# A change to a kernel

A Trainium2 kernel in raw Bass. Each change is traced through the code before it is run; then its result is given, and at the end why.

## The inputs

From the reference program:

~~~python
D_MODEL = 1024
BATCH = 1
SEQ = 512
DEPTH = 2
GRID_W = 64
CTX_LEN = 256
N_MIXERS = 2
RMS_EPS = 1e-6
RW_HEAD = 64
RW_WIDTH = D_MODEL
RW_HEADS = RW_WIDTH // RW_HEAD
W_LORA = 64
A_LORA = 64
RW_IN_COLS = 4 * RW_WIDTH + 2 * (W_LORA + A_LORA)
RW_MIX_COLS = 3 * RW_WIDTH + 2 * (W_LORA + A_LORA)
GN_EPS = 64e-5
DA_HEADS = 8
DA_HEAD = 64
DA_VHEAD = 2 * DA_HEAD
DA_QW = DA_HEADS * 2 * DA_HEAD
DA_VW = DA_HEADS * DA_VHEAD
DA_GW = DA_VW
DA_IN_COLS = 2 * DA_QW + DA_VW + DA_GW
SUBLN_EPS = 1e-5
ROPE_THETA = 10000.0
ROPE_FREQS = DA_HEAD // 4
Q_BLOCK = 128
N_A = (DEPTH + 1) // 2
N_B = DEPTH // 2
HEAD_DIM = 64
N_HEADS_MOBA = 6
N_HEADS_DIL = 6
N_HEADS_MEM = 4
D_MOBA = N_HEADS_MOBA * HEAD_DIM
D_DIL = N_HEADS_DIL * HEAD_DIM
D_MEM = N_HEADS_MEM * HEAD_DIM
D_MIX = D_MOBA + D_DIL + D_MEM
D_IN = 4 * D_MOBA + 4 * D_DIL + 2 * D_MEM
N_MEM = 256
MOBA_BLOCK = 256
MOBA_TOPK = 3
MOBA_Q_CHUNK = 32
DIL_PATTERNS = ((128, 1), (512, 4), (2048, 16))
EPS = 1e-6
def setup_inputs(seed=0):
    out = dict(first_inputs(seed))
    for name, value in second_inputs(seed + 1).items():
        if name != "x":
            out[name + "_2"] = value
    return out
def setup_inputs(seed=0):
    import zlib
    import numpy as np
    out = dict(_drawn_inputs(seed))
    spreads = {}
    factors = {'norm_g': 6.221,
     'rw_w2': 8.0,
     'rw_a0': 7.242,
     'rw_a2': 7.408,
     'rw_gn_g': 45.395,
     'rw_gn_b': 42.481,
     'da_qn': 8.0,
     'da_kn': 8.0,
     'da_lam': 8.0,
     'da_subln': 64.0,
     'mem_2': 2.775,
     'norm_g_2': 8.0,
     'mem_norm_g_2': 25.204,
     'qk_g_2': 8.0}
    for name, (base, spread) in spreads.items():
        noise = np.random.default_rng([zlib.crc32(name.encode()), seed]).standard_normal(out[name].shape)
        drawn = base * np.exp(spread * noise) if base else spread * noise
        out[name] = jnp.asarray(drawn.astype(out[name].dtype))
    for name, factor in factors.items():
        out[name] = (out[name] * factor).astype(out[name].dtype)
    return out
~~~

## The kernel

This version passes the check below. Parts that the changes do not touch are left out, as marked.

~~~python
from contextlib import ExitStack
import math
import numpy as np
import concourse.bass as bass
from concourse import mybir
ALU = mybir.AluOpType
ACT = mybir.ActivationFunctionType
F32 = mybir.dt.float32
F32R = mybir.dt.float32r
AX = mybir.AxisListType
NCTX, NLAT, NT = 256, 512, 768
NEG = -1.0e30
DECAY = math.exp(-0.5)
LAM_INIT = 0.8 - 0.6 * math.exp(-0.3)
NSLOT = 4
PCOLS = {}
_n = 0
for _name, _w in (("cs", 16), ("ada_b", 48), ("norm_g", 16), ("mu", 26), ("kk", 8), ("ka", 8), ("rk", 8),
                  ("gn_g", 8), ("gn_b", 8), ("a0", 16), ("qn", 1), ("kn", 1), ("subln", 1), ("ng2", 16),
                  ("mng2", 16), ("qkg", 12), ("lam", 256)):
    PCOLS[_name] = (_n, _w)
    _n += _w
NPAR = _n
CCOLS = {}
# ... lines 25 to 28 left out
NCON = _n
RCOLS = {"tri": (0, 512), "msk": (512, 512), "lvl": (1024, 2 * 6 * 128)}
NRC = 1024 + 1536
ACOLS = {"rot1": (0, 128), "rot2": (128, 128), "cos1": (256, 768), "sin1": (1024, 768)}
NAC = 1792
BCOLS = {"rot2": (0, 128), "cos2": (128, 512), "sin2": (640, 512), "mw1": (1152, 512), "mw2": (1664, 512)}
NBC = 2176
# ... lines 36 to 89 left out
class Prog:
    def __init__(self, nc, ctx):
        self.nc, self.ctx = nc, ctx
        self.q = {e: [] for e in ("pe", "act", "dve", "pool", "sp")}
        self.sem = {e: ctx.enter_context(nc.semaphore("s_" + e)) for e in self.q}
        self.n = {e: 0 for e in self.q}
        self.seen = {e: {} for e in self.q}
        self.slots = {}
    def wait(self, e, *toks):
        for t in toks:
            if t is None:
                continue
            if isinstance(t, list):
                self.wait(e, *t)
                continue
            s, v = t
            if self.seen[e].get(id(s), 0) < v:
                self.seen[e][id(s)] = v
                self.q[e].append(lambda eng, s=s, v=v: eng.wait_ge(s, v))
    def op(self, e, fn, *toks):
        self.wait(e, *toks)
        self.n[e] += 1
        s = self.sem[e]
        self.q[e].append(lambda eng: fn(eng).then_inc(s, 1))
        return (s, self.n[e])
    def quiet(self, e, fn, *toks):
        self.wait(e, *toks)
        self.q[e].append(fn)
    def dma(self, slot, dst, src, *toks, e="sp"):
        self.wait(e, *toks)
        if slot not in self.slots:
            self.slots[slot] = [self.ctx.enter_context(self.nc.semaphore("d_" + slot)), 0]
        r = self.slots[slot]
        r[1] += 16
        self.q[e].append(lambda eng, s=r[0]: eng.dma_start(dst, src).then_inc(s, 16))
        return (r[0], r[1])
    def last(self, e):
        return (self.sem[e], self.n[e]) if self.n[e] else None
    def final(self, toks):
        best = {}
        for s, v in toks:
            best[id(s)] = max(best.get(id(s), (s, 0)), (s, v), key=lambda t: t[1])
        return list(best.values())
    def play(self, e, eng):
        for f in self.q[e]:
            f(eng)
def build(nc, T):
    with ExitStack() as ctx:
        P = Prog(nc, ctx)
# ... lines 139 to 141 left out
        def _(e):
            P.play("sp", e)
        @block.gpsimd
        def _(e):
            P.play("pool", e)
        @block.scalar
        def _(e):
            P.play("act", e)
        @block.vector
        def _(e):
            P.play("dve", e)
        @block.tensor
        def _(e):
            P.play("pe", e)
def body(nc, ctx, P, T):
    def sb(c, name, cols):
        return c.enter_context(nc.sbuf_tensor(name, [128] + list(cols), F32))
    def pe(fn, *t):
        return P.op("pe", fn, *t)
    tables = [""]
    def act(out, in_, f, *t, scale=1.0, bias=0.0, accum=None):
        want = {ACT.Exp: "el", ACT.Ln: "el", ACT.Silu: "silu", ACT.Sigmoid: "sig", ACT.Tanh: "tanh"}.get(f)
        if want and want != tables[0]:
            tables[0] = want
            if want == "el":
                P.quiet("act", lambda e: e.preload_act_table_set("natural_log_exp_and_others"))
        if accum is None:
            return P.op("act", lambda e: e.activation(out, in_, f, bias=bias, scale=scale), *t)
        return P.op("act", lambda e: e.activation(out, in_, f, bias=bias, scale=scale, accum_out=accum), *t)
    def copy(e, out, in_, *t):
        if e == "act":
            return P.op("act", lambda g: g.activation(out, in_, ACT.Copy), *t)
        return P.op(e, lambda g: g.tensor_copy(out, in_), *t)
    def tt(e, out, a, b, o, *t):
        return P.op(e, lambda g: g.tensor_tensor(out, a, b, o), *t)
    def ts(e, out, a, s1, s2, o0, o1, *t):
        if o1 is None:
            return P.op(e, lambda g: g.tensor_scalar(out, a, s1, None, o0), *t)
        return P.op(e, lambda g: g.tensor_scalar(out, a, s1, s2, o0, o1), *t)
    def stt(out, a, s, b, o0, o1, *t):
        return P.op("dve", lambda g: g.scalar_tensor_tensor(out=out, in0=a, scalar=s, in1=b, op0=o0, op1=o1), *t)
    psum = ctx.enter_context(nc.psum_tensor("ps", [128, 8, 512], F32))
    bank_free = Banks()
    bank, bank2 = bank_free.take, bank_free.take2
    def mms(lst, *toks, skip=False):
        P.wait("pe", *toks)
        for k, (o, l, r, st, sp_) in enumerate(lst):
            f = lambda e, o=o, l=l, r=r, st=st, sp_=sp_: e.matmul(o, l, r, start=st, stop=sp_, skip_group_check=skip)
            if k == len(lst) - 1:
                return P.op("pe", f)
            P.quiet("pe", f)
# ... lines 193 to 196 left out
    P.t_in = [t_con, t_par]
    def C(name, a=0, n=None):
        o, w = CCOLS[name]
        return con[:, o + a:o + (w if n is None else a + n)]
    def Q(name, a=0, n=None):
        o, w = PCOLS[name]
        return par[:, o + a:o + (w if n is None else a + n)]
    ident, ones, blk = C("ident"), C("ones"), C("blk")
    EPS = {v: C("eps", k, 1) for k, v in enumerate((1e-6, 1e-5, 64e-5, 1e-12))}
    def transposes(lst, *toks):
        P.wait("pe", *toks)
        for k, (o, i) in enumerate(lst):
            f = lambda e, o=o, i=i: e.transpose(o, i, ident)
            if k == len(lst) - 1:
                return P.op("pe", f)
            P.quiet("pe", f)
    def sbr(c, name, cols):
        return c.enter_context(nc.sbuf_tensor(name, [128] + list(cols), F32R))
    def halves(out, src, eh, el, *toks):
        hi, lo = out
        t1 = copy(eh, hi, src, *toks)
        return [t1, tt(el, lo, src, hi.bitcast(F32), ALU.subtract, t1)]
    class Ring:
        def __init__(self, c, name, n, buf=None):
            self.buf, self.name, self.n, self.k = sb(c, name, [n, 8, 128]) if buf is None else buf, name, n, 0
            self.free = [[P.last(e) for e in ("pe", "act", "dve", "pool")]] * n
        def load(self, src):
            i = self.k % self.n
            self.k += 1
            return i, P.dma(f"{self.name}{i}", self.buf[:, i, :, :], src, self.free[i])
    class Halves:
        now = None
        def __init__(self, c, name, raw, n, plan, ahead=1, fill=True):
            self.raw, self.plan = Ring(c, name, raw), plan
            self.hi, self.lo = sbr(c, name + "h", [n, 8, 128]), sbr(c, name + "l", [n, 8, 128])
            self.n, self.ahead, self.k, self.made, self.loads, self.tok = n, ahead, 0, 0, [], {}
            self.free = [[P.last(e) for e in ("pe", "act", "dve", "pool")]] * n
            Halves.now = self
            if fill:
                self.fill()
        def fill(self):
            while len(self.loads) < min(len(self.plan), self.made + self.raw.n):
                self.loads.append(self.raw.load(self.plan[len(self.loads)]))
        def split(self, upto):
            while self.made < min(len(self.plan), upto):
                r, t = self.loads[self.made]
                i = self.made % self.n
                src = self.raw.buf[:, r, :, :]
                ts_ = halves((self.hi[:, i, :, :], self.lo[:, i, :, :]), src, "act", "pool", t, self.free[i])
                self.raw.free[r] = ts_
                self.tok[i] = ts_
                self.made += 1
                self.fill()
        def take(self):
            self.split(self.k + 1 + self.ahead)
            i = self.k % self.n
            self.k += 1
            return i, self.hi[:, i], self.lo[:, i], self.tok[i]
# ... lines 255 to 259 left out
    def modulation(layer, done, at):
        modc, AB = modcs[:, layer], ABs[:, layer]
        P.wait("pe", t_cs, t_con)
        ab = Q("ada_b", 24 * layer, 24).unsqueeze(2).to_broadcast([128, 24, 2])
        free = [None, None]
        out = []
        for c in range(6):
            R, mrow = at(c)
            i = bank()
            for kk in range(4):
                w, tw = R.load(T["ada"][layer, c, kk].rearrange("p a (b n) -> p (a b) n", b=4))
                rows = R.buf[:, w, :, :].rearrange("p (a b) n -> p a (b n)", a=2)
                t = mms([(psum[0:2, i, :], s0[:, 2 * kk + e, :], rows[:, e, :], kk + e == 0, kk + e == 4)
                         for e in range(2)], tw, bank_free[i])
                R.free[w] = t
                yield
            tr = copy("act", mrow[0:2, c % 2, :], psum[0:2, i, :], t, free[c % 2])
            bank_free[i] = [tr]
            yield
            i = bank()
            t = mms([(psum[:, i, 2 * m:2 * m + 2], mrow[0:2, c % 2, 128 * m:128 * m + 128], ident[0:2, 0:2], True, True)
                     for m in range(4)], tr, bank_free[i])
            free[c % 2] = t
            t1 = tt("dve", modc[:, 4 * c:4 * c + 4, :], psum[:, i, 0:8].rearrange("p (m s) -> p m s", s=2),
                    ab[:, 4 * c:4 * c + 4, :], ALU.add, t, t_par)
            bank_free[i] = [t1]
            out.append(t1)
        t2 = ts("dve", AB, modc[:, 8:16, :], 1.0, None, ALU.add, None, out)
        g = Q("norm_g", 8 * layer, 8).unsqueeze(2).to_broadcast([128, 8, 2])
        done[layer] = tt("dve", AB, AB, g, ALU.mult, t2)
    def rstd(src_sq, widths, R, lhs, eps, n, t_sq):
        out = []
        for (a, b) in widths:
            i = bank()
            t = mms([(psum[:, i, 0:b - a], lhs, src_sq[:, a:b], True, True)], t_sq, bank_free[i], t_con)
            out.append(rstd_of(i, R[:, a:b], src_sq[:, a:b], eps, n, t))
        return out
    def rstd_of(i, r, M, eps, n, t):
        m = psum[:, i, 0:r.shape[-1]]
        t1 = act(r, m, ACT.Ln, t, scale=1.0 / n, bias=EPS[eps])
        t2 = act(r, r, ACT.Exp, t1, scale=-0.5)
        t3 = ts("dve", M, m, 0.5 / n, 0.5 * eps, ALU.mult, ALU.add, t1)
        bank_free[i] = [t3]
        t4 = tt("pool", M, M, r, ALU.mult, t2, t3)
        t5 = tt("pool", M, M, r, ALU.mult, t4)
        return P.op("dve", lambda e: e.scalar_tensor_tensor(out=r, in0=M, scalar=1.5, in1=r, op0=ALU.subtract,
                                                            op1=ALU.mult, reverse0=True), t5)
    def spans(W):
        return [(0, 256), (256, 768)] if W == 768 else ([(0, 512)] if W == 512 else [(0, 256)])
    def normed(c, xT, W, tag, hT, A, B, streams, tk, n=3, free=None, own=False):
        hi, lo = hT
        rows = [sb(c, f"row{i}" + tag, [W]) for i in range(n)]
        R_ = sb(c, "R" + tag, [W])
        rfree = [None] * n
        banks = [(bank(), a, b) for a, b in spans(W)]
        tq = {}
        for k in range(9):
            if k < 8:
                tq[k] = act(rows[k % n][:, :], xT[:, k, :], ACT.Square, tk[k], rfree[k % n])
            if k:
                r = rows[(k - 1) % n]
                for i, a, b in banks:
                    t = mms([(psum[:, i, 0:b - a], ones, r[:, a:b], k == 1, k == 8)], tq[k - 1], t_con, bank_free[i])
                rfree[(k - 1) % n] = t
            if k < 8:
                yield
        tr = [rstd_of(i, R_[:, a:b], rows[-1][:, a:b], 1e-6, 1024.0, t) for i, a, b in banks]
        rfree = [[f, tr] for f in rfree]
        tb, th, out = {}, {}, []
        def place(k):
            return xT[:, k, :] if own else rows[k % n][:, :]
        def low(k):
            out.append(tt("pool" if k % 2 else "dve", lo[:, k, 0:W], place(k), hi[:, k, 0:W].bitcast(F32),
                          ALU.subtract, th[k], free))
            rfree[k % n] = out[-1]
        for k in range(10):
            if k < 8:
                r = place(k)
                tb[k] = [stt(r[:, a:b], xT[:, k, a:b], A(k, s), R_[:, a:b], ALU.mult, ALU.mult, tk["ab"],
                             tr if own else rfree[k % n], tk["out"][k] if "out" in tk else None)
                         for a, b, s in streams]
            if 0 < k < 9:
                th[k - 1] = copy("act", hi[:, k - 1, 0:W], place(k - 1), tb[k - 1], free)
            if k < 8 and B is not None:
                tb[k] = [act(r[:, a:b], r[:, a:b], ACT.Identity, t, bias=B(k, s))
                         for t, (a, b, s) in zip(tb[k], streams)]
            if k > 1:
                low(k - 2)
        tk["h"] = P.final(out)
    def product(hT, W, t_h, sink, o=0):
        hi, lo = hT
        Hv = Halves.now
        n, wh, wl, tw = Hv.take()
        last = []
        for a, b in spans(W):
            i = bank()
            P.wait("pe", tw, t_h, bank_free[i])
            z = psum[:, i, 0:b - a]
            lst = []
            for k in range(8):
                x, y = hi[:, k, o + a:o + b], lo[:, k, o + a:o + b]
                lst += [(z, wh[:, k, :], x, k == 0, False), (z, wh[:, k, :], y, False, False),
                        (z, wl[:, k, :], x, False, k == 7)]
            if b - a > 256:
                mms(lst[:12])
                yield
                lst = lst[12:]
            t = mms(lst)
            sink(i, a, b, t)
            Hv.free[n] = [t]
            yield
    def barrier():
        toks = [P.last(e) for e in ("pe", "act", "dve", "pool")]
        for e in P.q:
            P.wait(e, *toks)
    kit = Kit()
    kit.sb = sb
    kit.act = act
    kit.copy = copy
    kit.tt = tt
    kit.ts = ts
    kit.stt = stt
    kit.mms = mms
# ... lines 383 to 385 left out
    kit.bank_free = bank_free
# ... lines 387 to 398 left out
    kit.Halves = Halves
    kit.halves = halves
    kit.sbr = sbr
    kit.barrier = barrier
# ... lines 403 to 411 left out
class Banks:
    def __init__(self):
        self.free = [[] for _ in range(8)]
        self.order = list(range(8))
    def __getitem__(self, i):
        return self.free[i]
    def __setitem__(self, i, toks):
        self.free[i] = toks
        self.order.append(i)
    def take(self):
        return self.order.pop(0)
    def take2(self):
        for i in self.order:
            j = i ^ 1
            if j in self.order:
                self.order.remove(i)
                self.order.remove(j)
                return min(i, j)
        raise RuntimeError("no two banks side by side")
def pace(*gens):
    left = [[0, n, g] for g, n in gens]
    while left:
        x = min(left, key=lambda x: (x[0] + 1) / x[1])
        x[0] += 1
        try:
            next(x[2])
        except StopIteration:
            left.remove(x)
def weave(*gens):
    gens = list(gens)
    while gens:
        for g in list(gens):
            try:
                next(g)
            except StopIteration:
                gens.remove(g)
class Kit:
    pass
def time_mix(nc, P, T, g_):
    sb, act, copy, tt, ts, stt, mms, psum = g_.sb, g_.act, g_.copy, g_.tt, g_.ts, g_.stt, g_.mms, g_.psum
    bank, bank_free, C, Q = g_.bank, g_.bank_free, g_.C, g_.Q
    ident, blk, modc, AB = g_.ident, g_.blk, g_.modcs[:, 0], g_.ABs[:, 0]
    transposes, rstd, spans, product, barrier = g_.transposes, g_.rstd, g_.spans, g_.product, g_.barrier
    t_con, t_par = g_.t_con, g_.t_par
    A = lambda k, s: AB[:, k, s:s + 1]
    B = lambda k, s: modc[:, k, s:s + 1]
    c = ExitStack()
    hT = (g_.sbr(c, "hTh", [8, NT]), g_.sbr(c, "hTl", [8, NT]))
    plan = [T["rw_in"][32], T["rw_in"][33]]
    for gp in range(8):
        plan += [T["rw_in"][z + gp] for z in (8, 0, 16, 24)]
    hv = g_.Halves(c, "wa", 3, 2, plan, fill=False)
    cx = ExitStack()
    xT = sb(cx, "xT0", [8, NT])
    t_x = [P.dma(f"x{k}", xT[:, k, :], T["x"][:, k, :], e="act") for k in range(8)]
    mods = {}
    tk = dict(enumerate(t_x))
    nm = g_.normed(cx, xT, NT, "0", hT, A, B, [(0, 256, 1), (256, 768, 0)], tk, own=True)
    ring, mrow = g_.Ring(cx, "wm", 16), sb(cx, "mrow0", [2, 512])
    def sums():
        for k in range(8):
            next(nm)
            yield
    weave(g_.modulation(0, mods, lambda c: (ring, mrow)), sums())
    tk["ab"] = mods[0]
    hv.fill()
    hv.split(2)
    weave(nm)
    t_h = tk["h"]
    barrier()
    cx.close()
    lw2 = sb(c, "lw2", [4, 1024])
    w0b = sb(c, "w0b", [2, 1024])
    t_w2 = P.dma("lw2", lw2[:, :, :], T["lw2"])
    t_w0 = P.dma("w0b", w0b[:, :, :], T["w0b"])
    tl = sb(c, "tl", [NT])
# ... lines 488 to 509 left out
        def sink(b, a, e_, t):
            o = 1 if a == 0 else 2
            tp.append(copy("act", pad[:, a + o:e_ + o], psum[:, b, 0:e_ - a], t, t_zero, padfree[i]))
            bank_free[b] = [tp[-1]]
# ... lines 514 to 523 left out
    L_ = {}
# ... lines 525 to 531 left out
    M_ = {}
    def project(gp):
        u = gp % 2
        f = sfree[u]
        X = M_[gp] = {}
        yield from mix(8 + gp, kb[u], X, "k", f)
        yield from mix(gp, s7[u][:, 2, :], X, "r", f)
        yield from mix(16 + gp, s7[u][:, 4, :], X, "v", f)
        def sink(i, a, b, t):
            X["g"] = act(gbuf[u][:, 0, a:b], psum[:, i, 0:b - a], ACT.Silu, t, f)
            bank_free[i] = [X["g"]]
        yield from product(hT, NT, t_h, sink)
    def post(gp):
        u = gp % 2
        X = M_[gp]
        S7, k = s7[u], kb[u]
        sq, rr = sqb[u][:, 0, :], sqb[u][:, 1, :]
        col = Q("kk", gp, 1)
        t = ts("dve", S7[:, 3, :], k[:, :], col, None, ALU.mult, None, X["k"], sfree[u])
        tq = act(sq, S7[:, 3, :], ACT.Square, t, P.last("dve"), P.last("pool"))
        yield
        t = rstd(sq, spans(NT), rr, blk, 1e-12, 1.0, tq)
        t_kk = tt("dve", S7[:, 3, :], S7[:, 3, :], rr, ALU.mult, t)
        yield
        tb = {}
        for d in range(2):
            bd, kd = S7[:, 0 if d == 0 else 5, :], S7[:, 1 if d == 0 else 6, :]
            for a, b in spans(NT):
                i = bank()
                t = mms([(psum[:, i, 0:b - a], lw2[:, 2 + d, 128 * gp:128 * gp + 128], la[:, a:b], True, True)],
                        t_w2, t_la, bank_free[i])
                ta = act(bd[:, a:b], psum[:, i, 0:b - a], ACT.Sigmoid, t, sfree[u], bias=Q("a0", 8 * d + gp, 1))
                bank_free[i] = [ta]
            t = ts("dve", kd, bd, -1.0, Q("ka", gp, 1), ALU.add, ALU.mult, ta)
            t_kd = stt(kd, kd, 1.0, k[:, :], ALU.add, ALU.mult, t, X["k"])
            tb[d] = (t_kd, stt(bd, bd, -1.0, S7[:, 3, :], ALU.mult, ALU.mult, ta, t_kk))
            yield
        bon = sq
        t = tt("dve", bon, S7[:, 1, :], S7[:, 6, :], ALU.add, tb[0][0], tb[1][0])
        t = stt(bon, bon, Q("rk", gp, 1), S7[:, 2, :], ALU.mult, ALU.mult, t, X["r"])
        yield
        for a, b in spans(NT):
            i = bank()
            t1 = mms([(psum[:, i, 0:b - a], blk, bon[:, a:b], True, True)], t, bank_free[i])
            t1 = tt("dve", gbuf[u][:, 1, a:b], psum[:, i, 0:b - a], S7[:, 4, a:b], ALU.mult, t1, X["v"], sfree[u])
            bank_free[i] = [t1]
        w = [tb[0][1], tb[1][1], t1, X["g"], X["v"], X["r"]]
        td = []
        for n in range(6):
            td.append(P.dma(f"st{u}{n}", T["str"][gp, n], S7[:, :, 128 * n:128 * n + 128], *w, e="pool"))
        td.append(P.dma(f"sbg{u}", T["bg"][gp], gbuf[u][:, :, :], *w, e="pool"))
        sfree[u] = td + [t1, tb[0][1], tb[1][1]]
        stored.extend(td)
        yield
    nsg = [0]
    def decays():
        for d in range(2):
            for n in range(6):
                u = nsg[0] % 2
                nsg[0] += 1
                for z in range(2):
                    i = bank()
                    t = mms([(psum[:, i, :], tl[:, 128 * n:128 * n + 128], lw2[:, d, 512 * z:512 * z + 512],
                              True, True)], t_w2, t_tl, bank_free[i])
                    t = tt("dve", sgb[u][:, 512 * z:512 * z + 512], psum[:, i, :], w0b[:, d, 512 * z:512 * z + 512],
                           ALU.add, t, t_w0, sgfree[u])
                    bank_free[i] = [t]
                t = act(sgb[u][:, :], sgb[u][:, :], ACT.Sigmoid, t)
                t = P.dma(f"sgst{u}", T["sg"][d, n], sgb[u][:, :], t, e="pool")
                sgfree[u] = t
                stored.append(t)
                yield
    weave(project(0))
    dg = decays()
    for gp in range(8):
        if gp < 7:
            fill = [(dg, 12)] if gp == 1 else []
            pace((post(gp), 7), (project(gp + 1), 12), *fill)
        else:
            weave(post(gp))
    barrier()
    stored = P.final(stored)
    for e in P.q:
        P.wait(e, stored)
    c.close()
    c = ExitStack()
    rc = sb(c, "rc", [NRC])
    t_rc = P.dma("rc", rc[:, :], T["rc"])
    TRI = lambda d: rc[:, 256 * d:256 * d + 256]
    MSK = lambda d: rc[:, 512 + 256 * d:512 + 256 * d + 256]
    LVL = lambda d, l: rc[:, 1024 + (6 * d + l) * 128:1024 + (6 * d + l + 1) * 128]
    NL = 3
# ... lines 624 to 627 left out
    inv = c.enter_context(nc.sbuf_tensor("inv", [128, 2, 2048], F32R))
    idr = c.enter_context(nc.sbuf_tensor("idr", [128, 128], F32R))
    t_idr = copy("dve", idr[:, :], ident, t_con)
    S = sb(c, "S", [2, 2, 2, 128])
    keep = sb(c, "keep", [3, 2, 2560])
# ... lines 633 to 642 left out
    F_ = [0, 1, 2, 3, 4, 5]
    B_ = [1, 0, 5, 4, 3, 2]
# ... lines 645 to 655 left out
    def fetch(u):
# ... lines 657 to 659 left out
        X = X2[u] = {}
# ... lines 661 to 669 left out
    def prepare(u):
# ... lines 671 to 676 left out
        for d in range(2):
            X = x[d]
# ... lines 679 to 683 left out
            K_ = {nm: K2[z, nm, d] for nm in ("rho", "Lb", "Lk", "kt", "bt", "vt", "W1", "W2")}
            Pinv = at = tr[:, d, 0:256]
            AR = tr[:, d, 256:768].rearrange("p (q s t) -> p q s t", q=2, s=2)
            be, ka = tr[:, d, 768:1024], tr[:, d, 1024:1280]
            LKs = tr[:, d, 768:1280]
            LA = tr[:, d, 1280:1792]
# ... lines 690 to 753 left out
    def invert(u):
        x = X2[u]
        pw = [P.last("pe"), P.last("dve"), P.last("act"), P.last("pool")]
        for d in range(2):
            X = x[d]
# ... lines 759 to 767 left out
        for d in range(2):
            X = x[d]
# ... lines 770 to 775 left out
        for l in range(1, 6):
            for d in range(2):
                X = x[d]
# ... lines 779 to 786 left out
            for d in range(2):
                X = x[d]
# ... lines 789 to 801 left out
        for d in range(2):
            X = x[d]
# ... lines 804 to 816 left out
        for d in range(2):
            X = x[d]
# ... lines 819 to 824 left out
        for d in range(2):
            X = x[d]
# ... lines 827 to 839 left out
    def chain(u):
# ... lines 841 to 848 left out
        K_ = {(nm, d): K2[z, nm, d] for nm in ("rho", "Lb", "Lk", "kt", "bt", "vt", "W1", "W2") for d in range(2)}
        Ut = Ut2[:, u % 2]
        for s in range(2):
            half = (s, 1 - s)
            iu = bank()
            P.wait("pe", bank_free[iu])
            for d in range(2):
                r0 = 64 * half[d]
# ... lines 857 to 864 left out
            for d in range(2):
                r0 = 64 * half[d]
                if s == 0:
                    x[d]["io"] = bank()
                    P.wait("pe", bank_free[x[d]["io"]])
                io = x[d]["io"]
                x[d]["t_os"] = mms([(psum[:, io, 256 * s + 64 * p:256 * s + 64 * p + 64], S[:, d, s_cur[d], p, :],
# ... lines 872 to 898 left out
        for d in range(2):
            X = x[d]
            i = bank()
            lst = []
            for j, p in hl:
                o_ = psum[64 * j:64 * j + 64, i, 128 * p:128 * p + 128]
                cs = slice(64 * (2 * p + j), 64 * (2 * p + j) + 64)
                lst += [(o_, K_["vt", d][:, cs], hs(K_["Lk", d], 2 * j + p), True, False),
                        (o_, Ut[:, d, cs], hs(K_["Lb", d], 2 * j + p), False, True)]
            t = mms(lst, X["t_u"], bank_free[i])
            first = (tile[d], d) in ((0, 0), (1, 1), (2, 0), (3, 0), (4, 1), (5, 1))
            od = oT[:, :, X["tok"]]
# ... lines 911 to 917 left out
            for s in range(2):
                hf = s if d == 0 else 1 - s
                o2 = oT[:, :, 128 * tile[d] + 64 * hf:128 * tile[d] + 64 * hf + 64]
                t1 = tt("dve", o2, o2, psum[:, io, 256 * s:256 * s + 128].rearrange("p (q t) -> p q t", q=2),
                        ALU.add, t1, X["t_os"])
            bank_free[io] = [t1]
            t_o[g].append(t1)
            yield
    bgl = sb(c, "bgl", [2, 2, NT])
    ros = sb(c, "ro", [2, 3, NT])
    t_yst = []
    frees = [[None, None], [None, None]]
    def some(gen, n):
        for _ in range(n):
            if next(gen, 1):
                return
            yield
    def readout(gp):
        g = gp // 2
        w = gp % 2
        lfree = frees[w]
        o, sq, rr = (ros[:, w, z, :] for z in range(3))
        src = oTs[:, g % 2, gp % 2, :]
        tb = P.dma(f"bgl{w}", bgl[:, w, :, :], T["bg"][gp], lfree[0])
        for a, b in spans(NT):
            i = bank()
            t = mms([(psum[:, i, 0:b - a], blk, src[:, a:b], True, True)], t_o[g], bank_free[i])
            t = stt(o[:, a:b], psum[:, i, 0:b - a], -1.0 / 64, src[:, a:b], ALU.mult, ALU.add, t, lfree[1])
            bank_free[i] = [t]
        ofree.setdefault(g % 2, [])
        ofree[g % 2] = (ofree[g % 2] or []) + [t]
        yield
        tq = act(sq, o, ACT.Square, t, lfree[0])
        yield
        tr_ = rstd(sq, spans(NT), rr, blk, 64e-5, 64.0, tq)
        yield
        t = tt("dve", o, o, rr, ALU.mult, tr_)
        t = ts("dve", o, o, Q("gn_g", gp, 1), Q("gn_b", gp, 1), ALU.mult, ALU.add, t)
        yield
        t = tt("pool", o, o, bgl[:, w, 1, :], ALU.add, tb, t)
        t = tt("pool", o, o, bgl[:, w, 0, :], ALU.mult, t)
        lfree[0] = t
        lfree[1] = P.dma(f"ys{w}", T["y"][:, gp, :], o, t, e="pool")
        t_yst.append(lfree[1])
    fetch(0)
    fetch(1)
    weave(prepare(0))
    fetch(2)
    pace((invert(0), 15), (prepare(1), 8))
    for u in range(24):
        if u + 3 < 24:
            fetch(u + 3)
        parts = [(chain(u), 7)]
        if u + 1 < 24:
            parts.append((invert(u + 1), 15))
        if u + 2 < 24:
            parts.append((prepare(u + 2), 8))
        g, m = divmod(u, 6)
        if g and m in (1, 3):
            parts.append((readout(2 * (g - 1) + m // 2), 6))
        pace(*parts)
    old = keep[:, 0].rearrange("p d n -> p (d n)")
    ring = g_.Ring(c, "wm1", 4, old[:, 0:4096].rearrange("p (n k w) -> p n k w", n=4, k=8))
    mrow = old[:, 4096:5120].rearrange("p (n w) -> p n w", n=2)
    place = [(ring, mrow)]
    mg = g_.modulation(1, mods, lambda c: place[-1])
    pace((readout(6), 5), (readout(7), 5), (some(mg, 15), 15))
    barrier()
    for e in P.q:
        P.wait(e, P.final(t_yst))
    c.close()
    P.x2 = sb(g_.ctx, "x2", [8, 512])
    plan = [T["rw_out"][k] for k in range(8)]
    for h in range(8):
        plan += [T["da_in"][z + h] for z in (0, 8, 16, 24)]
    plan += [T["da_out"][k] for k in range(8)]
    for l in range(2):
        for pi in range(8):
            kind = min(pi // 3, 2)
# ... lines 997 to 1000 left out
                plan += [T["w_in2"][l, 24 + r], T["w_mkv"][l, r], T["w_mkv"][l, 2 + r], T["w_in2"][l, 26 + r]]
        plan += [T["w_out2"][l, k] for k in range(8)]
    hv = g_.Halves(g_.ctx, "wb", 3, 2, plan)
    P.c = ExitStack()
    ring, mrow = g_.Ring(P.c, "wm2", 11), sb(P.c, "mrow2", [2, 512])
    place.append((ring, mrow))
    P.c.close()
    P.h1 = (g_.sbr(P.c, "hT1h", [8, NT]), g_.sbr(P.c, "hT1l", [8, NT]))
    c = ExitStack()
    yr = [sb(c, f"yr{i}", [NT]) for i in range(4)]
    yT = (g_.sbr(c, "yTh", [8, NT]), g_.sbr(c, "yTl", [8, NT]))
    xT = sb(c, "xTb", [8, NT])
    t_xl = P.dma("xl", xT[:, :, :], T["x"], e="pool")
    yfree = [None] * 4
    def load_y(k):
        return P.dma(f"yl{k % 4}", yr[k % 4][:, :], T["y"][:, k, :], yfree[k % 4])
    t_yl = {k: load_y(k) for k in range(4)}
    weave(mg)
    hv.split(2)
    t_y = []
    for k in range(8):
        t = t_yl[k] if k < 4 else load_y(k)
        yfree[k % 4] = g_.halves((yT[0][:, k, :], yT[1][:, k, :]), yr[k % 4][:, :], "act", "dve", t)
        t_y.extend(yfree[k % 4])
    tk = {"ab": mods[1]}
    A1 = lambda k, s: g_.ABs[:, 1][:, k, s:s + 1]
    B1 = lambda k, s: g_.modcs[:, 1][:, k, s:s + 1]
    nm = g_.normed(c, xT, NT, "1", P.h1, A1, B1, [(0, 256, 1), (256, 768, 0)], tk, n=2, own=True)
    P.t_x1 = tk["out"] = []
    for k in range(8):
        def sink(i, a, b, t):
            s = 1 if a == 0 else 0
            stt(xT[:, k, a:b], psum[:, i, 0:b - a], modc[:, 16 + k, s:s + 1], xT[:, k, a:b], ALU.mult, ALU.add,
                t, t_xl)
            bank_free[i] = [P.last("dve")]
        weave(product(yT, NT, t_y, sink))
        tx = tk[k] = P.last("dve")
        P.t_x1.append(P.dma(f"xs{k}", T["x1"][:, k, :], xT[:, k, :], tx, e="pool"))
        if k:
            next(nm)
    weave(nm)
    P.t_h1 = tk["h"]
    barrier()
    for e in P.q:
        P.wait(e, P.t_x1)
    c.close()
class Scratch:
    def __init__(self, sb, c, W, tag, n):
        self.sets = [(sb(c, f"sq{tag}{i}", [W]), sb(c, f"R{tag}{i}", [W]), sb(c, f"tm{tag}{i}", [512])) for i in range(n)]
        self.free = [None] * n
        self.k = 0
    def take(self):
        i = self.k % len(self.sets)
        self.k += 1
        return i
def norm_rope(g_, buf, W, gcol, sc, t, table=None, a0=0):
# ... lines 1057 to 1073 left out
    g_.bank_free[i] = [t1]
# ... lines 1075 to 1078 left out
def tokens(g_, src, dst, n, t, *free):
    out = []
    for n0 in range(0, n, 4):
        n1 = min(n, n0 + 4)
        i = g_.bank()
        tm = g_.transposes([(g_.psum[:, i, 128 * (z - n0):128 * (z - n0) + 128], src[:, 128 * z:128 * z + 128])
                            for z in range(n0, n1)], t, g_.bank_free[i])
        out.append(g_.copy("dve", dst[:, n0:n1, :],
                           g_.psum[:, i, 0:128 * (n1 - n0)].rearrange("p (n c) -> p n c", c=128), tm, *free))
        g_.bank_free[i] = [out[-1]]
    return out
def diff_layer(nc, P, T, g_):
    sb, act, copy, tt, ts, stt, mms, psum = g_.sb, g_.act, g_.copy, g_.tt, g_.ts, g_.stt, g_.mms, g_.psum
    bank, bank2, bank_free, C, Q = g_.bank, g_.bank2, g_.bank_free, g_.C, g_.Q
    modc = g_.modcs[:, 1]
    barrier, product, transposes = g_.barrier, g_.product, g_.transposes
    x2, c, hT, t_h = P.x2, P.c, P.h1, P.t_h1
    yT = x2
# ... lines 1097 to 1110 left out
    def two(name, cols):
        return [sb(c, f"{name}{i}", cols) for i in range(2)]
    qb, kb, vb, gb = two("qb", [512]), two("kb", [NT]), two("vb", [6, 128]), two("gb", [512])
    sc = Scratch(sb, c, NT, "a", 2)
    NP_ = 3
# ... lines 1116 to 1123 left out
    t_y = []
# ... lines 1125 to 1128 left out
    def project(h):
        b = h % 2
        q, k, v, gg = qb[b], kb[b], vb[b], gb[b]
        f = fin[b]
        X = {}
        def into(key, dst):
            def sink(i, a, b, t):
                X.setdefault(key, []).append(copy("act", dst[:, a:b], psum[:, i, 0:b - a], t, f, vtf[0]))
                bank_free[i] = [X[key][-1]]
            return sink
        def gate(i, a, b, t):
            X["g"] = act(gg[:, :], psum[:, i, :], ACT.Silu, t, f)
            bank_free[i] = [X["g"]]
        yield from product(hT, 512, t_h, into("q", q), 256)
        gq = norm_rope(g_, q, 512, Q("qn"), sc, X["q"], table)
        next(gq)
        pk = product(hT, NT, t_h, into("k", k))
        yield next(pk)
        next(gq)
        yield next(pk)
        next(gq)
        yield next(pk)
        weave(pk)
        gk = norm_rope(g_, k, NT, Q("kn"), sc, X["k"], table, 256)
        tq = next(gq)
        next(gk)
        pv = product(hT, NT, t_h, into("v", vt))
        yield next(pv)
        next(gk)
        yield next(pv)
        next(gk)
        yield next(pv)
        weave(pv)
        tk = next(gk)
        pg = product(hT, 512, t_h, gate, 256)
        yield next(pg)
        tv = tokens(g_, vt, v, 6, X["v"], f)
        vtf[0] = P.last("pe")
        yield next(pg)
        weave(pg)
        ready[h] = (tq, tk, tv, X["g"])
    def attend(h):
        b = h % 2
        q, k, v, gg = qb[b], kb[b], vb[b], gb[b]
        tq, tk, tv, tg = ready[h]
        t_at = []
        S = {}
# ... lines 1176 to 1195 left out
        def differ(qt):
            u, te = S[qt]
            s_ = st[u]
            pr = (p0[u], p1[u])
            t = P.op("dve", lambda e, s_=s_: e.reciprocal(s_[:, 4:6], s_[:, 2:4]), te)
            t2 = ts("dve", s_[:, 5:6], s_[:, 5:6], nlam, None, ALU.mult, None, t, t_lam)
            ta = ts("dve", pr[1][:, :], pr[1][:, :], s_[:, 5:6], None, ALU.mult, None, t2)
            S[qt] = u, stt(pr[0][:, :], pr[0][:, :], s_[:, 4:5], pr[1][:, :], ALU.mult, ALU.add, ta)
        def combine(qt):
            u, ta = S[qt]
            pr = (p0[u], p1[u])
            for n0, n1 in ((0, 4), (4, 6)):
                i = bank()
                t = transposes([(psum[:, i, 128 * (n - n0):128 * (n - n0) + 128], pr[0][:, 128 * n:128 * n + 128])
                                for n in range(n0, n1)], ta, bank_free[i])
                t2 = copy("dve" if n0 else "act", aT[b][:, n0:n1, 128 * qt:128 * qt + 128],
                          psum[:, i, 0:128 * (n1 - n0)].rearrange("p (n c) -> p n c", c=128), t, fin[b])
                bank_free[i] = [t2]
                t_at.append(t2)
            pfree[u] = [t, ta]
        scores(0)
# ... lines 1217 to 1227 left out
        t_pv = mms([(psum[:, i, :], v[:, n, :], aT[b][:, n, :], n == 0, n == 5) for n in range(6)],
                   t_at, tv, bank_free[i])
        t = copy("act", yT[:, h, :], psum[:, i, :], t_pv)
        bank_free[i] = [t]
        u = sc.take()
        sq, R, _ = sc.sets[u]
        tq2 = act(sq[:, 0:512], yT[:, h, :], ACT.Square, t, sc.free[u])
        yield
        tr = g_.rstd(sq, [(0, 512)], R, g_.ones, 1e-5, 128.0, tq2)
        t = stt(yT[:, h, :], yT[:, h, :], subl, R[:, 0:512], ALU.mult, ALU.mult, tr, t_sl)
        sc.free[u] = [t]
        t = tt("pool", yT[:, h, :], yT[:, h, :], gg[:, :], ALU.mult, t, tg)
        fin[b] = [t_pv, t]
        t_y.append(t)
    th_y = []
    def split(h):
        th_y.extend(g_.halves((hT[0][:, h, 0:512], hT[1][:, h, 0:512]), yT[:, h, :], "act", "pool", t_y[h],
                              P.last("pe")))
    def splits():
        for h in range(7):
            yield
            split(h)
    weave(project(0))
    for h in range(8):
        if h < 7:
            pace((attend(h), 11), (project(h + 1), 10))
        else:
            weave(attend(h), splits())
    split(7)
    t_xl = P.dma("x1m", x2[:, :, :], T["x1"][:, :, 256:768], th_y)
    for k in range(8):
        def sink(i, a, b, t):
            stt(x2[:, k, :], psum[:, i, :], modc[:, 16 + k, 0:1], x2[:, k, :], ALU.mult, ALU.add, t, t_xl)
            bank_free[i] = [P.last("dve")]
        weave(product(hT, 512, th_y, sink))
    tx = P.last("dve")
    P.x2, P.t_x2 = x2, tx
    barrier()
    c.close()
def second_block(nc, P, T, g_):
    sb, act, copy, tt, ts, stt, mms, psum = g_.sb, g_.act, g_.copy, g_.tt, g_.ts, g_.stt, g_.mms, g_.psum
    bank, bank2, bank_free, C, Q = g_.bank, g_.bank2, g_.bank_free, g_.C, g_.Q
# ... lines 1270 to 1272 left out
    bc = sb(c, "bc", [NBC])
    t_bc = P.dma("bc", bc[:, :], T["bc"])
    hT = (g_.sbr(c, "hT2h", [8, 512]), g_.sbr(c, "hT2l", [8, 512]))
    hm = (g_.sbr(c, "hm2h", [8, 256]), g_.sbr(c, "hm2l", [8, 256]))
    yT = (g_.sbr(c, "yT2h", [8, 512]), g_.sbr(c, "yT2l", [8, 512]))
    yo = [sb(c, f"yo2{i}", [512]) for i in range(1)] * 2
    yfree = [None, None]
    vt = sb(c, "vt2", [512])
    vtf = [None]
    def two(name, cols):
        return [sb(c, f"{name}{i}", cols) for i in range(2)]
    qb, kb, vb, gb = two("qc", [512]), two("kc", [512]), two("vc", [4, 128]), two("gc", [512])
    sc = Scratch(sb, c, 512, "c", 3)
    NP_ = 4
# ... lines 1287 to 1294 left out
    def project(l, pi, t_h, t_m):
        kind = 0 if pi < 3 else (1 if pi < 6 else 2)
        b = pi % 2
        q, k, v, gg = qb[b], kb[b], vb[b], gb[b]
        f = fin[b]
        nk, src, th2, tab = (512, hT, t_h, table) if kind < 2 else (256, hm, t_m, None)
        X = {}
        def into(key, dst):
            def sink(i, a, b, t):
                X[key] = copy("act", dst[:, a:b], psum[:, i, 0:b - a], t, f, vtf[0])
                bank_free[i] = [X[key]]
            return sink
        def gate(i, a, b, t):
            X["g"] = act(gg[:, :], psum[:, i, :], ACT.Silu, t, f)
            bank_free[i] = [X["g"]]
        yield from product(hT, 512, t_h, into("q", q))
        gq = norm_rope(g_, q, 512, Q("qkg", 6 * l + 2 * kind, 1), sc, X["q"], tab)
        next(gq)
        pk = product(src, nk, th2, into("k", k))
        yield next(pk)
        tq = next(gq)
        yield next(pk, None)
        tq = next(gq)
        weave(pk)
        gk = norm_rope(g_, k, nk, Q("qkg", 6 * l + 2 * kind + 1, 1), sc, X["k"], tab)
        next(gk)
        pv = product(src, nk, th2, into("v", vt))
        yield next(pv)
        if tab:
            tq = next(gq)
        next(gk)
        yield next(pv, None)
        weave(pv)
        tk = next(gk)
        pg = product(hT, 512, t_h, gate)
        yield next(pg)
        if tab:
            tk = next(gk)
        tv = tokens(g_, vt, v, nk // 128, X["v"], f)
        vtf[0] = P.last("pe")
        yield next(pg)
        weave(pg)
        ready[pi] = (tq, tk, tv, X["g"])
    def attend(pi):
# ... lines 1339 to 1341 left out
        tq, tk, tv, tg = ready[pi]
        io = bank()
        P.wait("pe", bank_free[io])
        t_at = {0: [], 1: []}
        a_ = {}
        S = {}
# ... lines 1348 to 1373 left out
        def scale(j, qt):
            u, n, t = S[j, qt]
            s_, pp = st[u], pr[u]
            t = P.op("dve", lambda e: e.reciprocal(s_[:, 3:4], s_[:, 2:3]), t)
            S[j, qt] = u, n, ts("dve", pp[:, 0:n], pp[:, 0:n], s_[:, 3:4], None, ALU.mult, None, t)
        def finish(j, qt):
            u, n, ta = S[j, qt]
            pp = pr[u]
            i = bank()
            t = transposes([(psum[:, i, 128 * z:128 * z + 128], pp[:, 128 * z:128 * z + 128])
                            for z in range(n // 128)], ta, bank_free[i])
            pfree[u] = [t]
            t2 = copy("act" if qt % 2 else "dve", aT[a_[j]][:, 0:n // 128, 128 * qt:128 * qt + 128],
                      psum[:, i, 0:n].rearrange("p (n c) -> p n c", c=128), t, afree[a_[j]])
            bank_free[i] = [t2]
            t_at[j].append(t2)
        tpv = []
        def values(j):
            nkt = 4 if kind < 2 else 2
            lst = []
            for z in range(nkt):
                q0 = 128 * z if kind < 2 else 0
                lst.append((psum[64 * j:64 * j + 64, io, q0:512], v[:, z, 64 * j:64 * j + 64],
                            aT[a_[j]][:, z, q0:512], z == 0, z == nkt - 1))
            t = mms(lst, t_at[j], tv, skip=True)
            afree[a_[j]] = [t]
            tpv.append(t)
        order = [(j, qt) for j in range(2) for qt in range(4)]
        scores(*order[0])
# ... lines 1403 to 1409 left out
                finish(*order[z - 1])
            yield
            if z == 5:
                values(0)
        finish(*order[7])
        yield
        values(1)
        y = yo[pi % 2]
        t = tt("dve", y[:, :], psum[:, io, :], gg[:, :], ALU.mult, tpv, tg, yfree[0])
        bank_free[io] = [t]
        fin[b] = [tpv[-1], t]
        yfree[0] = g_.halves((yT[0][:, pi, :], yT[1][:, pi, :]), y[:, :], "act", "pool", t, t_out)
        t_y.extend(yfree[0])
    t_out = [None]
    def turn():
        for e in ("act", "dve", "pool"):
            P.wait(e, P.last("pe"), P.last("dve"), P.last("act"), P.last("pool"))
    cl = ExitStack()
    kx = {k: t_x for k in range(8)}
    kx["ab"] = None
    nx = g_.normed(cl, x2, 512, "n0", hT, lambda k, s: Q("ng2", k, 1), None, [(0, 512, 0)], kx)
    for l in range(2):
        Am = lambda k, s: Q("mng2", 8 * l + k, 1)
        mem = sb(cl, f"mem{l}", [8, 256])
        t_mem = P.dma("mem", mem[:, :, :], T["mem"], *[P.last(e) for e in ("pe", "act", "dve", "pool")])
        km = {k: t_mem for k in range(8)}
        km["ab"] = None
        weave(nx, g_.normed(cl, mem, 256, f"m{l}", hm, Am, None, [(0, 256, 0)], km, free=P.last("pe")))
        t_h, t_m = kx["h"], km["h"]
        cl.close()
        turn()
        cl = ExitStack()
        aT = [sb(cl, f"aTc{l}{i}", [4, 512]) for i in range(3)]
        t_y = []
        weave(project(l, 0, t_h, t_m))
        for pi in range(8):
            if pi < 7:
                pace((attend(pi), 10), (project(l, pi + 1, t_h, t_m), 8))
            else:
                weave(attend(pi))
        cl.close()
        turn()
        cl = ExitStack()
        if l == 0:
            kx = {"ab": None}
            nx = g_.normed(cl, x2, 512, "n1", hT, lambda k, s: Q("ng2", 8 + k, 1), None, [(0, 512, 0)], kx,
                           free=P.last("pe"))
        t_o = []
        for k in range(8):
            def sink(i, a, b, t):
                kx[k] = tt("dve", x2[:, k, :], psum[:, i, :], x2[:, k, :], ALU.add, t)
                bank_free[i] = [kx[k]]
                if l:
                    t_o.append(P.dma(f"out{k}", T["out"][:, k, :], x2[:, k, :], kx[k]))
# ... lines 1464 to 1467 left out
    cl.close()
    P.wait("sp", t_o)
def kernel(**inputs):
    import numpy as _np
# ... lines 1472 to 1474 left out
    I = {k: _np.asarray(v) for k, v in inputs.items()}
    def cm(a):
        return a.T.reshape(8, 128, -1).transpose(1, 0, 2)
    def wb(w):
        n = w.shape[-1] // 128
        lead = w.shape[:-2]
        k = len(lead)
        a = w.reshape(*lead, 8, 128, n, 128)
        return _np.ascontiguousarray(a.transpose(*range(k), k + 2, k + 1, k, k + 3))
    def cols(v):
        return v.reshape(-1, 128).T
    con, rc, ac, bc = constants()
    par = _np.zeros((128, NPAR), _np.float32)
    def put(name, a):
        o, w = PCOLS[name]
        par[:, o:o + w] = a.reshape(128, w)
# ... lines 1491 to 1500 left out
    two = lambda v: _np.tile(v, 2)[:, None]
# ... lines 1502 to 1525 left out
    T, feed = {}, {}
    for k, a in arrays.items():
        a = _np.ascontiguousarray(a)
        feed["in_" + k] = a
        T[k] = nc.dram_tensor("in_" + k, a.shape, _mybir.dt.float32, kind="ExternalInput").ap()
    for k, shape in (("str", (8, 6, 128, 7, 128)), ("bg", (8, 128, 2, 768)), ("sg", (2, 6, 128, 1024)),
                     ("y", (128, 8, 768))):
        T[k] = nc.dram_tensor("s_" + k + "_dram", shape, _mybir.dt.float32, kind="Internal").ap()
    T["x1"] = nc.dram_tensor("x1s", (128, 8, 768), _mybir.dt.float32, kind="Internal").ap()
    T["out"] = nc.dram_tensor("out_x", (128, 8, 512), _mybir.dt.float32, kind="ExternalOutput").ap()
# ... lines 1536 to 1540 left out
~~~

## The check

Each version is built for the chip and then run in the instruction-level simulator with its race detector on. The run must end, and the outputs must be finite and agree with the reference within bounds. A version can fail by a data race, a semaphore race, a deadlock, NaN or inf, wrong values, a read of memory that it has not written, or a refusal by the build. The simulator fills memory that was never written with NaN and refuses most reads of bytes that still belong to an earlier tile.

## Change 1, to the kernel above

~~~diff
--- before.py
+++ after.py
@@ -284,6 +284,7 @@
                     ab[:, 4 * c:4 * c + 4, :], ALU.add, t, t_par)
             bank_free[i] = [t1]
             out.append(t1)
+            yield
         t2 = ts("dve", AB, modc[:, 8:16, :], 1.0, None, ALU.add, None, out)
         g = Q("norm_g", 8 * layer, 8).unsqueeze(2).to_broadcast([128, 8, 2])
         done[layer] = tt("dve", AB, AB, g, ALU.mult, t2)
@@ -345,7 +346,7 @@
                          for t, (a, b, s) in zip(tb[k], streams)]
             if k > 1:
                 low(k - 2)
-        tk["h"] = P.final(out)
+        tk["h"] = out
     def product(hT, W, t_h, sink, o=0):
         hi, lo = hT
         Hv = Halves.now
@@ -353,18 +354,14 @@
         last = []
         for a, b in spans(W):
             i = bank()
-            P.wait("pe", tw, t_h, bank_free[i])
+            P.wait("pe", tw, bank_free[i])
             z = psum[:, i, 0:b - a]
-            lst = []
             for k in range(8):
                 x, y = hi[:, k, o + a:o + b], lo[:, k, o + a:o + b]
-                lst += [(z, wh[:, k, :], x, k == 0, False), (z, wh[:, k, :], y, False, False),
-                        (z, wl[:, k, :], x, False, k == 7)]
-            if b - a > 256:
-                mms(lst[:12])
-                yield
-                lst = lst[12:]
-            t = mms(lst)
+                t = mms([(z, wh[:, k, :], x, k == 0, False), (z, wh[:, k, :], y, False, False),
+                         (z, wl[:, k, :], x, False, k == 7)], t_h[k])
+                if b - a > 256 and k == 3:
+                    yield
             sink(i, a, b, t)
             Hv.free[n] = [t]
             yield
@@ -445,6 +442,11 @@
                 next(g)
             except StopIteration:
                 gens.remove(g)
+def some(gen, n):
+    for _ in range(n):
+        if next(gen, 1):
+            return
+        yield
 class Kit:
     pass
 def time_mix(nc, P, T, g_):
@@ -605,10 +607,10 @@
     dg = decays()
     for gp in range(8):
         if gp < 7:
-            fill = [(dg, 12)] if gp == 1 else []
+            fill = [(some(dg, 6), 6)] if gp == 1 else []
             pace((post(gp), 7), (project(gp + 1), 12), *fill)
         else:
-            weave(post(gp))
+            pace((post(gp), 7), (dg, 6))
     barrier()
     stored = P.final(stored)
     for e in P.q:
@@ -927,11 +929,6 @@
     ros = sb(c, "ro", [2, 3, NT])
     t_yst = []
     frees = [[None, None], [None, None]]
-    def some(gen, n):
-        for _ in range(n):
-            if next(gen, 1):
-                return
-            yield
     def readout(gp):
         g = gp // 2
         w = gp % 2
@@ -981,7 +978,7 @@
     mrow = old[:, 4096:5120].rearrange("p (n w) -> p n w", n=2)
     place = [(ring, mrow)]
     mg = g_.modulation(1, mods, lambda c: place[-1])
-    pace((readout(6), 5), (readout(7), 5), (some(mg, 15), 15))
+    pace((readout(6), 5), (readout(7), 5), (some(mg, 18), 18))
     barrier()
     for e in P.q:
         P.wait(e, P.final(t_yst))
@@ -1010,21 +1007,20 @@
     yr = [sb(c, f"yr{i}", [NT]) for i in range(4)]
     yT = (g_.sbr(c, "yTh", [8, NT]), g_.sbr(c, "yTl", [8, NT]))
     xT = sb(c, "xTb", [8, NT])
-    t_xl = P.dma("xl", xT[:, :, :], T["x"], e="pool")
     yfree = [None] * 4
     def load_y(k):
-        return P.dma(f"yl{k % 4}", yr[k % 4][:, :], T["y"][:, k, :], yfree[k % 4])
-    t_yl = {k: load_y(k) for k in range(4)}
-    weave(mg)
-    hv.split(2)
+        return P.dma(f"yl{k % 4}", yr[k % 4][:, :], T["y"][:, k, :], yfree[k % 4], e="pool")
     t_y = []
     for k in range(8):
-        t = t_yl[k] if k < 4 else load_y(k)
+        t = load_y(k)
         yfree[k % 4] = g_.halves((yT[0][:, k, :], yT[1][:, k, :]), yr[k % 4][:, :], "act", "dve", t)
-        t_y.extend(yfree[k % 4])
+        t_y.append(yfree[k % 4])
+    weave(mg)
+    t_xl = P.dma("xl", xT[:, :, :], T["x"])
     tk = {"ab": mods[1]}
     A1 = lambda k, s: g_.ABs[:, 1][:, k, s:s + 1]
     B1 = lambda k, s: g_.modcs[:, 1][:, k, s:s + 1]
+    hv.split(2)
     nm = g_.normed(c, xT, NT, "1", P.h1, A1, B1, [(0, 256, 1), (256, 768, 0)], tk, n=2, own=True)
     P.t_x1 = tk["out"] = []
     for k in range(8):
@@ -1241,7 +1237,7 @@
         t_y.append(t)
     th_y = []
     def split(h):
-        th_y.extend(g_.halves((hT[0][:, h, 0:512], hT[1][:, h, 0:512]), yT[:, h, :], "act", "pool", t_y[h],
+        th_y.append(g_.halves((hT[0][:, h, 0:512], hT[1][:, h, 0:512]), yT[:, h, :], "act", "pool", t_y[h],
                               P.last("pe")))
     def splits():
         for h in range(7):
@@ -1419,7 +1415,7 @@
         bank_free[io] = [t]
         fin[b] = [tpv[-1], t]
         yfree[0] = g_.halves((yT[0][:, pi, :], yT[1][:, pi, :]), y[:, :], "act", "pool", t, t_out)
-        t_y.extend(yfree[0])
+        t_y.append(yfree[0])
     t_out = [None]
     def turn():
         for e in ("act", "dve", "pool"):
~~~

### Trace

1. The hunks in order.
- `modulation`: one `yield` more per c, after `bank_free[i] = [t1]` and `out.append(t1)`.
- `normed`: `tk["h"]` becomes the whole list `out` instead of `P.final(out)`.
- `product`: the up-front PE wait loses `t_h`; each k gets its own `mms` of three matmuls waiting on `t_h[k]`.
- `some`: moves from inside `time_mix` to module level.
- `decays`: six steps at gp 1, the rest beside `post(7)`; touches `sgb`, `sgst0/1`, PSUM banks.
- `pace` with `mg`: 15 becomes 18.
- y loads: from the sp queue to the pool queue, before `weave(mg)`; `xl` moves from pool to sp, after `mg`; `t_y` gets one entry per k.
- `split` in `diff_layer` and `attend` in `second_block`: `extend` becomes `append`.

2. Modulation yields. Per c there are four in the kk loop, one after the copy and the new one, so 6 per c and 36 in all; formerly 30. `some(mg, 18)` makes 18 calls: c=0 takes 1 to 6, c=1 takes 7 to 12, c=2 takes 13 to 18. Call 18 stops after `t1` of c=2. Call 19 runs `at(3)`, which is `place[-1]`. Could c=3 still see `wm1` inside the closed `keep`? No: `place.append((ring, mrow))` stands before `weave(mg)`, so c=3 to 5 use `wm2` and `mrow2`. No old `mrow` read remains after `c.close()`, since the c=2 transposing matmuls run before call 18 returns. At the new yield no bank is held: `bank_free[i] = [t1]` has already returned it.

3. First use, `weave(g_.modulation(0, ...), sums())`. `sums` takes eight steps and holds two banks, taken at the first `next(nm)`; `modulation` holds one. Three of eight is safe. `mods[0]` is read after the weave, when the generator has finished. A longer generator changes only the interleaving.

4. `wm2` and `mrow2` occupy bytes that `P.h1` takes next: 11·8·128·4 = 45056 plus 2·512·4 = 4096 gives 49152; `P.h1` is 2·8·768·4 = 49152. So `yr`, allocated after `P.h1`, does not touch the ring, and loading y before `mg` runs is no overlap. Can `normed` write `P.h1` while `mg` still reads the ring? The first `hi` copy waits on `tb[k]`, whose `stt` waits on `tk["ab"]` = `mods[1]`; that waits through `t2` on every `t1` in `out`, and those wait on the PE. The chain covers the last ring read and the last `mrow` read.

5. Loads of y on pool. For k = 0 to 3, `yfree` is None; the targets are fresh in `c`, and pool has passed `barrier()` and the waits on `P.final(t_yst)`, so `T["y"]` has landed. For k=4 the pool waits on `yfree[0]`, both the act and the dve halving of `yr[0]`; both readers are then finished. The semaphore `d_yl0` goes 16 then 32, and the second DMA is issued only after act passed the wait for 16 (the dve half waits on act's copy), so no two increments are in flight on it. k=7 repeats this with slot 3. The Trainium skill's DMA page warns that queue order does not order completions and that the full 16 means all the data landed; nothing here leans on queue order. A plain fp32 copy from GpSimd is legal.

6. `xl` on sp. `xT` lies in `c`, and sp also passed `barrier()`. The sink's `stt` waits on `t_xl` before reading `xT`. `nm` reads `xT[:, k]` only after `tk[k]`, a DVE token later than that `stt`. Could sp stall for ever ahead of `xl`? The twelfth `wm2` load reuses slot 0 and waits on the c=3, kk=0 matmul, which needs only its own DMA, a bank and `s0`. More generally, each token in these waits belongs to an instruction already traced, and each queue plays in trace order, so no cycle can form.

7. `normed`'s list. `low(k - 2)` runs for k = 2 to 9, so `out` has eight entries, `out[k]` being the `lo` write of row k. Is `hi` of row k covered as well? `low(k)` waits on `th[k]`, the act copy into `hi[:, k]`, so waiting on `out[k]` covers both. `th[k]` waits on all of `tb[k]`, both streams, including the Identity bias step when B is given. Even rows are dve and odd rows pool, and the PE now waits on each by value.

8. `product` by hand, span (256, 768): take bank i, wait `tw` and `bank_free[i]`. k=0 waits `t_h[0]`, and its first matmul has start=True; k=1 to 3 follow, then a yield, as after the former 12 matmuls; k=4 to 7 follow, with stop at the last `wl` matmul. The sink gets the token from k=7. Span (0, 256) has no inner yield, as formerly. The number of yields is unchanged, so `project`'s hand-counted `next(pk)` calls still fit. Between the two parts other generators issue to other banks, since i is not back in `order`. The PSUM page's zero region is one bank × quadrant, so no other group's start clears this one's bits.

9. Does every printed caller give an index of 0 to 7?
- `tk["h"]`, `P.t_h1`, `kx["h"]` and `km["h"]` are `out`, length 8.
- In `time_mix`, `t_y.append(yfree[k % 4])` gives eight pairs, each stored as a fresh list, so later assignment to `yfree` does not change it. `P.wait` recurses into lists, so both act and dve are waited on. With `extend` the index would have been wrong; it was changed.
- `th_y`: `splits` gives 0 to 6, then `split(7)`; `weave` exhausts `splits` first. The `x1m` DMA takes the nested list through the same recursion.
- `second_block`: `t_y` has eight pairs before the output products.
The calls within `mix` and lines 488 to 509, and the call at 1464 to 1467, are left out.

10. Did another access rely on the dropped up-front wait? At its end a product has waited on all eight tokens, so a later `P.last("pe")`, as in `free=P.last("pe")` or `turn()`, covers at least as much as before. `Hv.free[n]` takes the k=7 token, after all reads of `wh` and `wl`.

11. `decays`. It has 2·6 = 12 yields. Six calls at gp 1 finish d=0. At gp 7, `pace` runs `dg` until StopIteration, so d=1 completes and `stored` gets all twelve before `P.final(stored)`. `nsg` is 6, so u=0 continues, and `sgfree[0]` holds that buffer's store token. `tl`, `lw2` and `w0b` live until `c.close()`. `post(7)` and `decays` hold one bank each at a time. The allocation of `sgb` is left out; in the passing version `decays` already ran beside `post(1)` and `project(2)`, which between them use the buffers of both parities.

12. `some` is a module function that uses only its arguments, so both uses in `time_mix` resolve.

13. Weighing: no fault was found. The riskiest new access is the PE read of `hi`/`lo` row k before the later rows exist; `low`'s wait on `th[k]` with `t_h[k]` in `mms` closes it. The rest of the risk lies in the omitted callers. The forecast is a pass.

Verdict before the run: it passes the check (chance of passing: 91 in 100).

### Result

The version passed the check.

## Why change 1 passed

A near version failed with a data race:

~~~text
RaceCondition: Single-core race (core 0)
WRITE(yTh) without proper synchronization with prior op READ(keep) which is PE instruction #7921, but this WRITE is only synchronized with PE instructions through #7920.
Prior Instruction I-23933 :  PE Matmult wait:S[d_ys1]>=64 out=[dt.float32@ps_set+2560:[[4096, 128], [1, 2]]] in=[dt.float32@con_set:[[392, 2], [1, 2]], dt.float32@keep_set+4096:[[15360, 2], [1, 128]]] start_tensor_calc=True stop_tensor_calc=True tile_size=(32, 128) tile_position=(0, 0) 
[cut]
~~~

From that version to this one:

~~~diff
--- before.py
+++ after.py
@@ -285,4 +285,5 @@
             bank_free[i] = [t1]
             out.append(t1)
+            yield
         t2 = ts("dve", AB, modc[:, 8:16, :], 1.0, None, ALU.add, None, out)
         g = Q("norm_g", 8 * layer, 8).unsqueeze(2).to_broadcast([128, 8, 2])
@@ -978,5 +979,5 @@
     place = [(ring, mrow)]
     mg = g_.modulation(1, mods, lambda c: place[-1])
-    pace((readout(6), 5), (readout(7), 5), (some(mg, 15), 15))
+    pace((readout(6), 5), (readout(7), 5), (some(mg, 18), 18))
     barrier()
     for e in P.q:
~~~

The tightest place is the old `mrow`, a view of `keep`, whose bytes `yTh` takes after `c.close()`. This change puts the y `halves` before `weave(mg)`, so the last read of that view must be traced before `barrier()`.

The added `yield` makes six stops per c. `some(mg, 18)` therefore stops after `t1` of c=2, with that c's matmuls from `mrow` already issued, and `barrier()` covers them.

The near version has five stops per c and `some(mg, 15)`. Call 15 stops after the copy into `mrow` of c=2, with its four small matmuls still to come. `weave(mg)` then issues them after the `halves`. The message names such a matmul: two partitions of `keep_set+4096`, the `c % 2 == 0` half of `mrow`, carrying the `d_ys1` wait that follows `barrier()`. It is PE #7921, while the write to `yTh` is ordered only through #7920.

The starting kernel also used 15, but there `weave(mg)` came before the `halves`. ACT's later copies into `mrow2` (c=3 to 5), each waiting on a later PE token, ordered ACT's `yTh` writes.

The rule comes from the code and the message: a write must be ordered after every earlier read of the same bytes.

On a chip. No chip run of this version is shown, and a pass in the simulator leaves that open.

The trace in hindsight. The forecast was right. Step 2 decided it: six stops per c, 36 against 30, and the c=2 matmuls issued before call 18 returns. The near run confirms that point.



Step 2 named the closing order without naming `yTh` as the tenant that would collide; step 4 compared new buffers only with the `wm2` bytes. Recounted: 45056 + 4096 = 49152, equal to `P.h1`; twelve `wm2` loads on eleven slots; twelve `decays` stops.

Steps 9 and 11 rested partly on left-out lines (`mix`, the `sgb` allocation). The pass settles those doubts for the simulator only.

To carry over. When a change moves writes ahead of a paused generator's remaining work, count its stops to see whether any read of a closed buffer is still to be issued after the barrier.
